# Attention on raw-semaphore engines: PSUM bank assignment and cross-engine ordering of the probability transposes, value mixing and score matmuls

A Trainium2 kernel in raw Bass, reviewed for correctness before it was run.

## The reference

~~~python
import math
import jax, jax.numpy as jnp
from jax import lax
import numpy as np
D_MODEL = 2048
BATCH = 1
SEQ = 512
DEPTH = 1
D_MIX = D_MODEL
POOL_WIDTH = D_MIX // 2
SSM_WIDTH = D_MIX - POOL_WIDTH
POOL_WINDOWS = (2, 4, 8, 16)
N_POOL_GROUPS = len(POOL_WINDOWS)
POOL_GROUP = POOL_WIDTH // N_POOL_GROUPS
SSM_GROUP = 16
N_SSM_GROUPS = SSM_WIDTH // SSM_GROUP
SSM_STATE = 64
PLE_DIM = 256
EPS = 1e-6
DT_MIN = 1e-3
DT_MAX = 1e-1
A_RE_MAX = -1e-4
def rmsnorm(x, gain):
    x32 = x.astype(jnp.float32)
    y = x32 * lax.rsqrt(jnp.mean(x32 * x32, axis=-1, keepdims=True) + EPS)
    return (y * gain.astype(jnp.float32)).astype(x.dtype)
def pool_mixer(u, w_pool, pool_scale):
    B, L, _ = u.shape
    ug = u.astype(jnp.float32).reshape(B, L, N_POOL_GROUPS, POOL_GROUP)
    t = jnp.arange(L)
    outs = []
    for g, w in enumerate(POOL_WINDOWS):
        v = ug[:, :, g]
        cs = jnp.cumsum(v, axis=1)
        lagged = jnp.pad(cs, ((0, 0), (w, 0), (0, 0)))[:, :L]
        count = jnp.minimum(t + 1, w).astype(jnp.float32)[None, :, None]
        outs.append((cs - lagged) / count - v)
    pooled = jnp.stack(outs, axis=2)
    mixed = jnp.einsum('blgc,gcd->blgd', pooled, w_pool.astype(jnp.float32))
    out = mixed.reshape(B, L, POOL_WIDTH) * pool_scale.astype(jnp.float32)
    return out.astype(u.dtype)
def _scan_combine(e1, e2):
    ar1, ai1, br1, bi1 = e1
    ar2, ai2, br2, bi2 = e2
    ar = ar2 * ar1 - ai2 * ai1
    ai = ar2 * ai1 + ai2 * ar1
    br = ar2 * br1 - ai2 * bi1 + br2
    bi = ar2 * bi1 + ai2 * br1 + bi2
    return (ar, ai, br, bi)
def ssm_mixer(u, a_re, a_im, log_dt, b_re, b_im, c_re, c_im, d_skip, w_glu):
    B, L, _ = u.shape
    f32 = jnp.float32
    u32 = u.astype(f32).reshape(B, L, N_SSM_GROUPS, SSM_GROUP)
    lam_re = jnp.minimum(a_re.astype(f32), A_RE_MAX)
    lam_im = a_im.astype(f32)
    dt = jnp.exp(log_dt.astype(f32))[:, None]
    mag = jnp.exp(lam_re * dt)
    ang = lam_im * dt
    ab_re = mag * jnp.cos(ang)
    ab_im = mag * jnp.sin(ang)
    den = lam_re * lam_re + lam_im * lam_im
    n_re = ab_re - 1.0
    n_im = ab_im
    q_re = (n_re * lam_re + n_im * lam_im) / den
    q_im = (n_im * lam_re - n_re * lam_im) / den
    br = b_re.astype(f32)
    bi = b_im.astype(f32)
    bb_re = q_re[..., None] * br - q_im[..., None] * bi
    bb_im = q_re[..., None] * bi + q_im[..., None] * br
    bu_re = jnp.einsum('blgc,gnc->blgn', u32, bb_re)
    bu_im = jnp.einsum('blgc,gnc->blgn', u32, bb_im)
    shp = (1, L, N_SSM_GROUPS, SSM_STATE)
    a_re_t = jnp.broadcast_to(ab_re[None, None], shp)
    a_im_t = jnp.broadcast_to(ab_im[None, None], shp)
    _, _, s_re, s_im = lax.associative_scan(
        _scan_combine, (a_re_t, a_im_t, bu_re, bu_im), axis=1)
    y = (jnp.einsum('blgn,gcn->blgc', s_re, c_re.astype(f32))
         - jnp.einsum('blgn,gcn->blgc', s_im, c_im.astype(f32))
         + d_skip.astype(f32).reshape(N_SSM_GROUPS, SSM_GROUP) * u32)
    y = y.reshape(B, L, SSM_WIDTH)
    g = jax.nn.gelu(y)
    hg = g @ w_glu.astype(f32)
    out = hg[..., :SSM_WIDTH] * jax.nn.sigmoid(hg[..., SSM_WIDTH:])
    return out.astype(u.dtype)
def first_inputs(seed: int = 0) -> dict:
    key = jax.random.key(seed)
    ks = jax.random.split(key, 20)
    f32 = jnp.float32
    n = lambda k, shape, s: jax.random.normal(k, shape, f32) * s
    x = jax.random.normal(ks[0], (BATCH, SEQ, D_MODEL), f32)
    p = jax.random.normal(ks[1], (DEPTH, BATCH, SEQ, PLE_DIM), f32)
    norm_gain = 1.0 + n(ks[2], (DEPTH, D_MODEL), 0.02)
    w_in = n(ks[3], (DEPTH, D_MODEL, 2 * D_MIX), D_MODEL ** -0.5)
    w_pool = n(ks[4], (DEPTH, N_POOL_GROUPS, POOL_GROUP, POOL_GROUP), POOL_GROUP ** -0.5)
    pool_scale = 1.0 + n(ks[5], (DEPTH, POOL_WIDTH), 0.02)
    a_re = -0.5 + n(ks[6], (DEPTH, N_SSM_GROUPS, SSM_STATE), 0.01)
    a_im = (math.pi * jnp.arange(SSM_STATE, dtype=f32))[None, None, :] + n(
        ks[7], (DEPTH, N_SSM_GROUPS, SSM_STATE), 0.01)
    log_dt = jax.random.uniform(ks[8], (DEPTH, N_SSM_GROUPS), f32,
                                math.log(DT_MIN), math.log(DT_MAX))
    b_scale = (2.0 * SSM_GROUP) ** -0.5
    b_re = n(ks[9], (DEPTH, N_SSM_GROUPS, SSM_STATE, SSM_GROUP), b_scale)
    b_im = n(ks[10], (DEPTH, N_SSM_GROUPS, SSM_STATE, SSM_GROUP), b_scale)
    c_scale = SSM_STATE ** -0.5
    c_re = n(ks[11], (DEPTH, N_SSM_GROUPS, SSM_GROUP, SSM_STATE), c_scale)
    c_im = n(ks[12], (DEPTH, N_SSM_GROUPS, SSM_GROUP, SSM_STATE), c_scale)
    d_skip = n(ks[13], (DEPTH, SSM_WIDTH), 1.0)
    w_glu = n(ks[14], (DEPTH, SSM_WIDTH, 2 * SSM_WIDTH), SSM_WIDTH ** -0.5)
    w_out = n(ks[15], (DEPTH, D_MIX, D_MODEL), D_MIX ** -0.5)
    w_ple = n(ks[16], (DEPTH, PLE_DIM, D_MODEL), PLE_DIM ** -0.5)
    w_ple_gate = n(ks[17], (DEPTH, D_MODEL, D_MODEL), D_MODEL ** -0.5)
    final_gain = 1.0 + n(ks[18], (D_MODEL,), 0.02)
    return {"x": x, "p": p, "norm_gain": norm_gain, "w_in": w_in, "w_pool": w_pool,
            "pool_scale": pool_scale, "a_re": a_re, "a_im": a_im, "log_dt": log_dt,
            "b_re": b_re, "b_im": b_im, "c_re": c_re, "c_im": c_im, "d_skip": d_skip,
            "w_glu": w_glu, "w_out": w_out, "w_ple": w_ple, "w_ple_gate": w_ple_gate,
            "final_gain": final_gain}
def first_block(x, p, norm_gain, w_in, w_pool, pool_scale, a_re, a_im, log_dt, b_re, b_im,
              c_re, c_im, d_skip, w_glu, w_out, w_ple, w_ple_gate, final_gain):
    h = x
    for i in range(DEPTH):
        hn = rmsnorm(h, norm_gain[i])
        proj = hn @ w_in[i]
        pool_in = proj[..., :POOL_WIDTH]
        pool_gate = proj[..., POOL_WIDTH:2 * POOL_WIDTH]
        ssm_in = proj[..., 2 * POOL_WIDTH:2 * POOL_WIDTH + SSM_WIDTH]
        ssm_gate = proj[..., 2 * POOL_WIDTH + SSM_WIDTH:]
        ya = pool_mixer(pool_in, w_pool[i], pool_scale[i]) * jax.nn.silu(pool_gate)
        yb = ssm_mixer(ssm_in, a_re[i], a_im[i], log_dt[i], b_re[i], b_im[i],
                       c_re[i], c_im[i], d_skip[i], w_glu[i]) * jax.nn.silu(ssm_gate)
        h = h + jnp.concatenate([ya, yb], axis=-1) @ w_out[i]
        h = h + (p[i] @ w_ple[i]) * jax.nn.sigmoid(h @ w_ple_gate[i])
    return rmsnorm(h, final_gain)
HEAD_DIM = 128
N_HEADS_TOTAL = D_MODEL // HEAD_DIM
N_HEADS_A = N_HEADS_TOTAL // 2
N_HEADS_B = N_HEADS_TOTAL - N_HEADS_A
DIFF_QK_DIM = HEAD_DIM // 2
WIDTH_A = N_HEADS_A * HEAD_DIM
WIDTH_B = N_HEADS_B * HEAD_DIM
MIX_WIDTH = WIDTH_A + WIDTH_B
IN_PROJ_WIDTH = 3 * WIDTH_A + 3 * WIDTH_B
DILATED_PATTERNS = ((128, 1), (512, 4), (2048, 16))
D_FF = -(-8 * D_MODEL // (3 * 256)) * 256
ROPE_THETA = 10000.0
RMS_EPS = 1e-6
Q_BLOCK = 128
def rmsnorm_2(x, g):
    xf = x.astype(jnp.float32)
    y = xf * lax.rsqrt(jnp.mean(xf * xf, axis=-1, keepdims=True) + RMS_EPS)
    return (y * g.astype(jnp.float32)).astype(x.dtype)
def rope(x, positions):
    e = x.shape[-1]
    half = e // 2
    inv = ROPE_THETA ** (-jnp.arange(half, dtype=jnp.float32) / half)
    ang = positions.astype(jnp.float32)[..., None] * inv
    ang = ang.reshape(ang.shape[:2] + (1,) * (x.ndim - 3) + (half,))
    cos, sin = jnp.cos(ang), jnp.sin(ang)
    xf = x.astype(jnp.float32)
    x1, x2 = xf[..., :half], xf[..., half:]
    return jnp.concatenate([x1 * cos - x2 * sin, x2 * cos + x1 * sin], axis=-1).astype(x.dtype)
def dilated_window_attention(q, k, v, window, dilation):
    B, S, H, E = q.shape
    n = window // dilation
    L = S // dilation
    nblk = -(-L // n)
    Lp = nblk * n
    def to_blocks(a):
        a = a.reshape(B, L, dilation, H, E)
        a = jnp.pad(a, ((0, 0), (0, Lp - L), (0, 0), (0, 0), (0, 0)))
        return a.reshape(B, nblk, n, dilation, H, E)
    def with_prev(a):
        prev = jnp.pad(a, ((0, 0), (1, 0), (0, 0), (0, 0), (0, 0), (0, 0)))[:, :-1]
        return jnp.concatenate([prev, a], axis=2)
    qb = to_blocks(q)
    kc = with_prev(to_blocks(k))
    vc = with_prev(to_blocks(v))
    s = jnp.einsum('bnqrhe,bnkrhe->bnrhqk', qb, kc).astype(jnp.float32)
    qi = jnp.arange(n)[:, None]
    kj = jnp.arange(2 * n)[None, :]
    dist = qi + n - kj
    band = (dist >= 0) & (dist <= n)
    blk = jnp.arange(nblk)[:, None, None]
    mask = band[None] & ((blk > 0) | (kj[None] >= n))
    s = jnp.where(mask[None, :, None, None], s, -jnp.inf)
    m = jnp.max(s, axis=-1, keepdims=True)
    p = jnp.exp(s - m)
    den = jnp.sum(p, axis=-1)
    o = jnp.einsum('bnrhqk,bnkrhe->bnqrhe', p, vc.astype(jnp.float32))
    o = o / den.transpose(0, 1, 4, 2, 3)[..., None]
    lse = (m[..., 0] + jnp.log(den)).transpose(0, 1, 4, 2, 3)
    o = o.reshape(B, Lp, dilation, H, E)[:, :L].reshape(B, S, H, E)
    lse = lse.reshape(B, Lp, dilation, H)[:, :L].reshape(B, S, H)
    return o, lse
def dilated_mixture_attention(q, k, v):
    outs, lses = [], []
    for window, dilation in DILATED_PATTERNS:
        o, lse = dilated_window_attention(q, k, v, window, dilation)
        outs.append(o)
        lses.append(lse)
    w = jax.nn.softmax(jnp.stack(lses, axis=0), axis=0)
    return jnp.sum(w[..., None] * jnp.stack(outs, axis=0), axis=0)
def differential_attention(q, k, v, lam):
    B, S, _, H, e = q.shape
    n_q = S // Q_BLOCK
    q_blocks = q.reshape(B, n_q, Q_BLOCK, 2, H, e).transpose(1, 0, 2, 3, 4, 5)
    kpos = jnp.arange(S)
    vf = v.astype(jnp.float32)
    def one_block(args):
        bi, qblk = args
        s = jnp.einsum('bqmhe,bkmhe->bmhqk', qblk, k).astype(jnp.float32)
        qpos = bi * Q_BLOCK + jnp.arange(Q_BLOCK)
        causal = kpos[None, :] <= qpos[:, None]
        s = jnp.where(causal, s, -jnp.inf)
        a = jax.nn.softmax(s, axis=-1)
        attn = a[:, 0] - lam * a[:, 1]
        return jnp.einsum('bhqk,bkhe->bqhe', attn, vf)
    out = lax.map(one_block, (jnp.arange(n_q), q_blocks))
    return out.transpose(1, 0, 2, 3, 4).reshape(B, S, H, v.shape[-1])
def second_inputs(seed: int = 0) -> dict:
    key = jax.random.key(seed)
    ks = jax.random.split(key, 20)
    f32 = jnp.float32
    def nrm(k, shape, scale):
        return jax.random.normal(k, shape, f32) * scale
    def gain(k):
        return 1.0 + nrm(k, (DEPTH, D_MODEL), 0.05)
    x = jax.random.normal(ks[0], (BATCH, SEQ, D_MODEL), f32)
    c = jax.random.normal(ks[1], (BATCH, D_MODEL), f32)
    offset = jax.random.randint(ks[2], (BATCH, 1), 0, 4096, dtype=jnp.int32)
    positions = offset + jnp.arange(SEQ, dtype=jnp.int32)[None, :]
    return {
        "x": x,
        "c": c,
        "positions": positions,
        "w_ada": nrm(ks[3], (DEPTH, D_MODEL, 6 * D_MODEL), 0.5 * D_MODEL ** -0.5),
        "b_ada": nrm(ks[4], (DEPTH, 6 * D_MODEL), 0.02),
        "g_pre_attn": gain(ks[5]),
        "w_in": nrm(ks[6], (DEPTH, D_MODEL, IN_PROJ_WIDTH), D_MODEL ** -0.5),
        "g_out_a": 1.0 + nrm(ks[7], (DEPTH, HEAD_DIM), 0.05),
        "lambda_q1": nrm(ks[8], (DEPTH, DIFF_QK_DIM), 0.1),
        "lambda_k1": nrm(ks[9], (DEPTH, DIFF_QK_DIM), 0.1),
        "lambda_q2": nrm(ks[10], (DEPTH, DIFF_QK_DIM), 0.1),
        "lambda_k2": nrm(ks[11], (DEPTH, DIFF_QK_DIM), 0.1),
        "g_subln_b": 1.0 + nrm(ks[12], (DEPTH, HEAD_DIM), 0.05),
        "w_out": nrm(ks[13], (DEPTH, MIX_WIDTH, D_MODEL), MIX_WIDTH ** -0.5),
        "g_post_attn": gain(ks[14]),
        "g_pre_ffn": gain(ks[15]),
        "w_gate": nrm(ks[16], (DEPTH, D_MODEL, D_FF), D_MODEL ** -0.5),
        "w_up": nrm(ks[17], (DEPTH, D_MODEL, D_FF), D_MODEL ** -0.5),
        "w_down": nrm(ks[18], (DEPTH, D_FF, D_MODEL), D_FF ** -0.5),
        "g_post_ffn": gain(ks[19]),
    }
def second_block(x, c, positions, w_ada, b_ada, g_pre_attn, w_in, g_out_a,
              lambda_q1, lambda_k1, lambda_q2, lambda_k2, g_subln_b, w_out,
              g_post_attn, g_pre_ffn, w_gate, w_up, w_down, g_post_ffn):
    B, S, _ = x.shape
    scale_a = HEAD_DIM ** -0.5
    scale_b = DIFF_QK_DIM ** -0.5
    for l in range(DEPTH):
        lambda_init = 0.8 - 0.6 * math.exp(-0.3 * l)
        mod = jax.nn.silu(c) @ w_ada[l] + b_ada[l]
        sh_a, sc_a, gt_a, sh_f, sc_f, gt_f = [m[:, None, :] for m in jnp.split(mod, 6, axis=-1)]
        h = rmsnorm_2(x, g_pre_attn[l]) * (1.0 + sc_a) + sh_a
        proj = h @ w_in[l]
        qa, ka, va, qb, kb, vb = jnp.split(proj, 6, axis=-1)
        qa = rope(qa.reshape(B, S, N_HEADS_A, HEAD_DIM), positions) * scale_a
        ka = rope(ka.reshape(B, S, N_HEADS_A, HEAD_DIM), positions)
        va = va.reshape(B, S, N_HEADS_A, HEAD_DIM)
        oa = dilated_mixture_attention(qa, ka, va).astype(x.dtype)
        oa = rmsnorm_2(oa, g_out_a[l])
        qb = rope(qb.reshape(B, S, 2, N_HEADS_B, DIFF_QK_DIM), positions) * scale_b
        kb = rope(kb.reshape(B, S, 2, N_HEADS_B, DIFF_QK_DIM), positions)
        vb = vb.reshape(B, S, N_HEADS_B, HEAD_DIM)
        lam = (jnp.exp(jnp.sum(lambda_q1[l].astype(jnp.float32) * lambda_k1[l].astype(jnp.float32)))
               - jnp.exp(jnp.sum(lambda_q2[l].astype(jnp.float32) * lambda_k2[l].astype(jnp.float32)))
               + lambda_init)
        ob = differential_attention(qb, kb, vb, lam).astype(x.dtype)
        ob = rmsnorm_2(ob, g_subln_b[l]) * (1.0 - lambda_init)
        mix = jnp.concatenate([oa.reshape(B, S, WIDTH_A), ob.reshape(B, S, WIDTH_B)], axis=-1)
        x = x + gt_a * rmsnorm_2(mix @ w_out[l], g_post_attn[l])
        h = rmsnorm_2(x, g_pre_ffn[l]) * (1.0 + sc_f) + sh_f
        f = (jax.nn.silu(h @ w_gate[l]) * (h @ w_up[l])) @ w_down[l]
        x = x + gt_f * rmsnorm_2(f, g_post_ffn[l])
    return x
def setup_inputs(seed=0):
    out = dict(first_inputs(seed))
    for name, value in second_inputs(seed + 1).items():
        if name != "x":
            out[name + "_2"] = value
    return out
def reference(
    x, p, norm_gain, w_in, w_pool, pool_scale, a_re, a_im, log_dt, b_re, b_im, c_re, c_im,
    d_skip, w_glu, w_out, w_ple, w_ple_gate, final_gain, c_2, positions_2, w_ada_2, b_ada_2,
    g_pre_attn_2, w_in_2, g_out_a_2, lambda_q1_2, lambda_k1_2, lambda_q2_2, lambda_k2_2,
    g_subln_b_2, w_out_2, g_post_attn_2, g_pre_ffn_2, w_gate_2, w_up_2, w_down_2, g_post_ffn_2,
):
    x = first_block(
        x, p, norm_gain, w_in, w_pool, pool_scale, a_re, a_im, log_dt, b_re, b_im, c_re, c_im,
        d_skip, w_glu, w_out, w_ple, w_ple_gate, final_gain,
    )
    return second_block(
        x, c_2, positions_2, w_ada_2, b_ada_2, g_pre_attn_2, w_in_2, g_out_a_2, lambda_q1_2,
        lambda_k1_2, lambda_q2_2, lambda_k2_2, g_subln_b_2, w_out_2, g_post_attn_2, g_pre_ffn_2,
        w_gate_2, w_up_2, w_down_2, g_post_ffn_2,
    )
_drawn_inputs = setup_inputs
def setup_inputs(seed=0):
    import zlib
    import numpy as np
    out = dict(_drawn_inputs(seed))
    spreads = {}
    factors = {'norm_gain': 5.49,
     'pool_scale': 8.0,
     'a_re': 64.0,
     'a_im': 41.984,
     'log_dt': 42.064,
     'b_re': 59.024,
     'b_im': 59.128,
     'c_re': 59.432,
     'c_im': 58.4,
     'final_gain': 2.741,
     'g_pre_attn_2': 3.83,
     'g_out_a_2': 22.126,
     'lambda_k1_2': 4.821,
     'lambda_q2_2': 64.0,
     'lambda_k2_2': 64.0,
     'g_subln_b_2': 24.564,
     'g_post_attn_2': 10.019,
     'g_pre_ffn_2': 2.985,
     'g_post_ffn_2': 11.849,
     'w_ple_gate': 2.99}
    for name, (base, spread) in spreads.items():
        noise = np.random.default_rng([zlib.crc32(name.encode()), seed]).standard_normal(out[name].shape)
        drawn = base * np.exp(spread * noise) if base else spread * noise
        out[name] = __import__('jax').numpy.asarray(drawn.astype(out[name].dtype))
    for name, factor in factors.items():
        out[name] = (out[name] * factor).astype(out[name].dtype)
    return out
~~~

## The kernel before

This version passed the check below.

Parts that the change does not touch are left out, as marked.

~~~python
import concourse.bass as bass
from concourse import mybir
from contextlib import ExitStack
import numpy as np
FP32 = mybir.dt.float32
FP32R = mybir.dt.float32r
I32 = mybir.dt.int32
ALU = mybir.AluOpType
ACT = mybir.ActivationFunctionType
AX = mybir.AxisListType
P = 128
S = 512
D = 2048
DT = D // P
TILES = 16
EPS = 1e-6
N_HEADS = 16
SSM_GROUPS, SSM_C, SSM_N = 64, 16, 64
MIX_TILES = 8
FF_TILES = 44
FF_CHUNK = 4
FF_CHUNKS = FF_TILES // FF_CHUNK
U_IN, U_GLU = 0, 32
U_OUT = U_GLU + 8
U_PLE = U_OUT + DT
U_PG = U_PLE + 2
U_QKV = U_PG + DT
U_OUT2 = U_QKV + 3 * N_HEADS
U_FFN = U_OUT2 + DT
FFN_UNITS = 2 * FF_CHUNK + 4
UNITS = U_FFN + FF_CHUNKS * FFN_UNITS
O_IN, O_GLU = 0, 32
O_OUT = O_GLU + 16
O_PLE = O_OUT + DT
O_PG = O_PLE + DT
O_QKV = O_PG + DT
O_OUT2 = O_QKV + 3 * N_HEADS
O_FFN = O_OUT2 + DT
FFN_OUTS = 2 * FF_CHUNK + DT
READ0 = 4
X_IN, X_GLU = 0, DT
X_OUT = X_GLU + MIX_TILES
X_PLE = X_OUT + DT
X_PG = X_PLE + 2
X_QKV = X_PG + DT
X_OUT2 = X_QKV + DT
X_FFN = X_OUT2 + DT
X_HID = X_FFN + DT
ADA_BLOCKS, ADA_W = 8, 1536
ADA_T = ADA_W // P
V_G1, V_GF, V_GPRE, V_GPOST, V_GPF, V_GPOF = (i * DT for i in range(6))
V_PS = 6 * DT
V_DS = V_PS + MIX_TILES
V_GOA = V_DS + MIX_TILES
V_GSB = V_GOA + 1
V_BADA = V_GSB + 1
V_C = V_BADA + 6 * DT
V_W = V_C + DT
C_ID, C_ONE = 0, P
C_INVA, C_INVB, C_SGA, C_SGB, C_PAR, C_HALF, C_EPS, C_HPI = 256, 257, 258, 259, 260, 262, 263, 264
C_RC = 265
C_IOTA = C_RC + 64
C_BAND = C_IOTA + 32
C_MAGIC = C_BAND + 31
C_W = C_MAGIC + 2
MAGIC = 12582912.0
TWO_PI = 6.283185307179586
PI_IN = 3.1415925
PI2_HI = 6.28125
PI2_MID = 2029.0 / 2 ** 20
PI2_LO = TWO_PI - PI2_HI - PI2_MID
LAMBDA_INIT = 0.2
BLK = [0, P, 3 * P, 6 * P]
NEG = -1.0e30
def build(nc, w_units, w_ada, x_t, p_t, vec_d, con_d, mask_d, ssm_par, ssm_b, ssm_c, w_pool_d,
          lam_d, pos_d, out_d, x2_d, x3_d):
    base = (nc.sbuf_base + 31) // 32 * 32
    def at(name, off, shape, dt=FP32):
        return nc.alloc_sbuf_tensor_at(name, shape, dt, offset=base + off)
    K = 1024
    RAW = at("RAW", 0, [P, 2, TILES * P])
    WH = at("WH", 16 * K, [P, 2, TILES * P], FP32R)
    WL = at("WL", 32 * K, [P, 2, TILES * P], FP32R)
    ADA = at("ADA", 48 * K, [P, 2, ADA_W])
    ADACC = at("ADACC", 60 * K, [P, ADA_W])
    X0 = 66 * K
    XH = at("XH", X0, [P, DT, S], FP32R)
    XL = at("XL", X0 + 32 * K, [P, DT, S], FP32R)
    SQ = at("SQ", X0, [P, DT, S])
    B0 = X0 + 64 * K
    XV = at("XV", B0, [P, DT, S])
    SQ1 = at("SQ1", B0 + 32 * K, [P, DT, S])
    PROJ = at("PROJ", B0, [P, 2 * DT, S])
    RES = at("RES", B0, [P, DT, S])
    BB = at("BB", B0 + 32 * K, [P, DT, S])
    T0 = B0 + 64 * K
    CON = at("CON", T0, [P, C_W])
    VEC = at("VEC", T0 + 1600, [P, V_W])
    MOD = at("MOD", T0 + 2528, [P, 6 * DT])
    RSTD = at("RSTD", T0 + 2912, [P, S])
    SIG = at("SIG", T0 + 4960, [P, 2, S])
    PART3 = at("PART3", 64 * K, [P, S])
    TMP = at("TMP", T0 + 9056, [P, S])
    SM1 = at("SM1", T0 + 11104, [P, 128])
    assert base + T0 + 11104 + 512 <= nc.sbuf_usable_end
    IDENT = CON[:, C_ID:C_ID + P]
    ONES = CON[:, C_ONE:C_ONE + P]
    CS = SM1[:, 0:DT]
    PARTS = [TMP[:, :], SIG[:, 0, :], SIG[:, 1, :], PART3[:, :]]
    PA = at("PA", X0, [P, 2, 16 + S])
    PB = at("PB", X0 + 4224, [P, 2, 16 + S])
    PC = at("PC", X0 + 8448, [P, 2, 16])
    PL = at("PL", X0 + 9 * K, [P, MIX_TILES, S])
    WPOOL = at("WPOOL", X0 + 25 * K, [P, 4, 2, 256])
    BT = at("BT", X0, [P, 8, 2, 2, P])
    CW = at("CW", X0 + 16 * K, [P, SSM_GROUPS, 2, 32])
    F0 = at("F0", X0 + 32 * K, [P, 2, S])
    FK = at("FK", X0 + 36 * K, [P, 2, S])
    TIME = at("TIME", X0 + 40 * K, [P, S])
    SP = at("SP", X0 + 44 * K, [P, 20, SSM_GROUPS])
    G0 = X0 + 49 * K
    BIN = at("BIN", G0, [P, 2, 1024])
    BF = at("BF", G0 + 8 * K, [P, 1024])
    BTMP = at("BTMP", 60 * K, [P, 1024])
    FR = at("FR", G0, [P, 2, S])
    SIN = at("SIN", G0 + 4 * K, [P, 2, S])
    COS = at("COS", G0 + 8 * K, [P, S])
    RR = at("RR", G0 + 10 * K, [P, 2, S])
    COS1 = at("COS1", 60 * K, [P, S])
    Z1 = at("Z1", 62 * K, [P, S])
    Z2 = at("Z2", 64 * K, [P, S])
    ROPE = at("ROPE", 48 * K, [P, 4, S])
    MASK = at("MASK", 56 * K, [P, 3, S])
    POSI = at("POSI", X0, [P, S], I32)
    RT = at("RT", X0 + 2 * K, [P, 6, S])
    LAMV = at("LAMV", X0 + 16 * K, [P, 4, 64])
    QR = at("QR", B0, [P, S])
    KR = at("KR", B0 + 2 * K, [P, S])
    VT = at("VT", B0 + 4 * K, [P, S])
    VS = at("VS", B0 + 6 * K, [P, 4, P])
    SMX = at("SMX", B0 + 8 * K, [P, 2, 10 * P])
    PT = at("PT", B0 + 18 * K, [P, 10 * P])
    RT2 = at("RT2", B0 + 23 * K, [P, S])
    SML = at("SML", B0 + 25 * K, [P, 64])
    FH = at("FH", B0 + 32 * K, [P, FF_CHUNK, S], FP32R)
    FL = at("FL", B0 + 40 * K, [P, FF_CHUNK, S], FP32R)
    FV = at("FV", B0 + 48 * K, [P, S])
    def f32(ap):
        return ap.bitcast(FP32)
    def row(t, i):
        return t[:, bass.ds(i, 1), :].rearrange("p a n -> p (a n)")
    with ExitStack() as ctx:
        PS = ctx.enter_context(nc.psum_tensor("PS", [P, 8, S], FP32))
        def sem(name):
            return ctx.enter_context(nc.semaphore(name))
# ... lines 156 to 174 left out
        saved, save_go, misc_loaded, rope_v, rope_a, lam_v, lam_a = (
            sem(n) for n in ("saved", "save_go", "misc_loaded", "rope_v", "rope_a", "lam_v", "lam_a"))
        rope_ready, vt_ready, vtr_done, vs_ready, qk_done = (
            sem(n) for n in ("rope_ready", "vt_ready", "vtr_done", "vs_ready", "qk_done"))
        nm_ready, p_ready, pw_ready, tp_done, pt_ready, pv_done, mix_ready = (
            sem(n) for n in ("nm_ready", "p_ready", "pw_ready", "tp_done", "pt_ready", "pv_done", "mix_ready"))
        hsq_ready, hsum_done, hstd_ready, hrec_ready, hb_done, hb_used = (
            sem(n) for n in ("hsq_ready", "hsum_done", "hstd_ready", "hrec_ready", "hb_done", "hb_used"))
# ... lines 183 to 193 left out
        def frac(gp, g, slot):
            gp.wait_ge(turn_ready, g + 1)
            if not isinstance(g, int) or g >= 2:
                gp.wait_ge(trig_ready, g - 1)
            gp.tensor_tensor(FR[:, slot, :], F0[:, slot, :], FK[:, slot, :], ALU.subtract).then_inc(frac_ready, 1)
        def rotate_back_sin(gp, g, slot):
            gp.wait_ge(r_ready, g + 1)
            if not isinstance(g, int) or g >= 1:
                gp.wait_ge(y_done, g)
            gp.tensor_tensor(Z2[:, :], RR[:, slot, :], SIN[:, slot, :], ALU.mult).then_inc(z2_ready, 1)
# ... lines 204 to 215 left out
            ada_loads(2, 62)
            gp.wait_ge(out_read, READ0 + O_GLU)
            gp.dma_start(WPOOL[:, :, :, :], w_pool_d).then_inc(pool_loaded, 16)
            gp.dma_start(SP[:, 0:3, :], ssm_par).then_inc(ssm_loaded, 16)
            gp.dma_start(BIN[:, :, :], ssm_b).then_inc(ssm_loaded, 16)
            gp.wait_ge(prm_v, 4)
            gp.dma_start(BIN[:, :, :], ssm_c).then_inc(cw_loaded, 16)
            frac(gp, 0, 0)
            frac(gp, 1, 1)
            for j in range(2):
                rotate_back_sin(gp, j, j)
                frac(gp, j + 2, j)
            with gp.Fori(1, SSM_GROUPS // 2 - 1) as i:
                for j in range(2):
                    rotate_back_sin(gp, 2 * i + j, j)
                    frac(gp, 2 * i + j + 2, j)
            for j in range(2):
                rotate_back_sin(gp, SSM_GROUPS - 2 + j, j)
            ada_loads(64, 64)
        def rms_sqrt(act, n, scale):
            act.wait_ge(ms_ready, n)
            act.activation(RSTD[:, :], PS[:, 6, :], ACT.Sqrt, bias=CON[:, C_EPS:C_EPS + 1],
                           scale=scale).then_inc(sd_ready, 1)
        def step_units(act, prep_hi, unit0, out0, units):
            with act.Fori(0, units // 2) as i:
                for s in range(2):
                    prep_hi(unit0 // 2 + i + (s + 1) // 2, (s + 1) % 2)
                    act.wait_ge(out_done, out0 + 2 * i + s + 1)
        def modulated_hi(act, n, gain, shift):
            act.wait_ge(src_ready, n)
            for t in range(DT):
                act.wait_ge(x_freed, 2 + t if n == 5 else 2 + DT + t)
                act.activation(XH[:, t, :], mod_tile(n, t), ACT.Identity,
                               bias=MOD[:, shift + t:shift + t + 1]).then_inc(xh_ready, 1)
        def mod_tile(n, t):
            return (BB if n == 5 else RES)[:, t, :]
        def act_attention(act, prep_hi):
            def exps(h, kind):
                act.wait_ge(nm_ready, h + 1)
                maps = 1 if kind == "A" else 2
                scale = P ** -0.5 if kind == "A" else 64 ** -0.5
                for m in range(maps):
                    for b in range(4):
                        w = (b + 1) * P
                        blk = SMX[:, m, BLK[b]:BLK[b] + w]
                        col = 4 * m + b
                        kw = {} if kind == "A" else {"accum_out": SML[:, 16 + col:17 + col]}
                        ins = act.activation(blk, blk, ACT.Exp, bias=SML[:, 8 + col:9 + col],
                                             scale=scale, **kw)
                ins.then_inc(p_ready, 1)
            def pt_copies(h, prev):
                if prev:
                    act.wait_ge(pv_done, h)
                for b in range(4):
                    act.wait_ge(tp_done, 4 * h + b + 1)
                    w = (b + 1) * P
                    act.activation(PT[:, BLK[b]:BLK[b] + w], PS[:, 2 + b % 2, 0:w], ACT.Copy)\
                       .then_inc(pt_ready, 1)
            def v_copy(h, prev):
                if prev:
                    act.wait_ge(pv_done, h)
                act.wait_ge(vtr_done, h + 1)
                act.activation(VS[:, :, :], PS[:, 7, :].rearrange("p (a n) -> p a n", a=4), ACT.Copy)\
                   .then_inc(vs_ready, 1)
            def step(i, c, prev, second=False):
                h = 2 * i + c
                half, o = U_QKV // 2 + 3 * i, O_QKV + 3 * h
                for k in range(3):
                    u = 3 * c + k
                    prep_hi(half + (u + 1) // 2, (u + 1) % 2)
                    if k == 0 and prev:
                        exps(h - 1, prev)
                    act.wait_ge(out_done, o + k + 1)
                if prev:
                    pt_copies(h - 1, not second)
                v_copy(h, prev)
            step(0, 0, None)
            step(0, 1, "A", True)
            with act.Fori(1, 4) as i:
                step(i, 0, "A")
                step(i, 1, "A")
            step(4, 0, "A")
            step(4, 1, "B")
            with act.Fori(5, 8) as i:
                step(i, 0, "B")
                step(i, 1, "B")
            exps(15, "B")
            for h in range(N_HEADS):
                if h == N_HEADS - 1:
                    pt_copies(15, True)
                if h >= 2:
                    act.wait_ge(hsum_done, h - 1)
                act.wait_ge(mix_ready, h + 1)
                act.activation(SIG[:, h % 2, :], BB[:, h, :], ACT.Square).then_inc(hsq_ready, 1)
        @block.scalar
        def _(act):
            for c in range(4):
                act.dma_start(XV[:, 4 * c:4 * c + 4, :], x_t[:, 4 * c:4 * c + 4, :]).then_inc(x_loaded[c], 16)
            def prep_hi(half, slot):
                act.wait_ge(raw_loaded[slot], 16 * (half + 1))
                act.activation(WH[:, slot, :], RAW[:, slot, :], ACT.Copy).then_inc(hi_ready, 1)
            def split_hi(n, srcs):
                act.wait_ge(src_ready, n)
                for t, src in enumerate(srcs):
                    act.activation(XH[:, t, :], src, ACT.Copy).then_inc(xh_ready, 1)
            def squares(n, src, dst):
                act.wait_ge(src_ready, n)
                for c in range(4):
                    act.activation(dst[:, 4 * c:4 * c + 4, :], src[:, 4 * c:4 * c + 4, :], ACT.Square)\
                       .then_inc(sq_ready, 1)
            act.wait_ge(con_loaded, 32)
            act.activation(CS, VEC[:, V_C:V_C + DT], ACT.Silu).then_inc(cs_ready, 1)
            for c in range(4):
                act.wait_ge(x_loaded[c], 16)
                act.activation(SQ1[:, 4 * c:4 * c + 4, :], XV[:, 4 * c:4 * c + 4, :], ACT.Square)\
                   .then_inc(sq_ready, 1)
                for t in range(4 * c, 4 * c + 4):
                    act.activation(XH[:, t, :], XV[:, t, :], ACT.Copy, scale=VEC[:, V_G1 + t:V_G1 + t + 1])\
                       .then_inc(xh_ready, 1)
            prep_hi(0, 0)
            rms_sqrt(act, 1, 1.0 / D)
            step_units(act, prep_hi, U_IN, O_IN, 32)
            act.wait_ge(out_read, READ0 + O_GLU)
            act.activation(PROJ[:, 8:16, :], PROJ[:, 8:16, :], ACT.Silu).then_inc(gates_ready, 1)
            act.activation(PROJ[:, 24:32, :], PROJ[:, 24:32, :], ACT.Silu).then_inc(gates_ready, 1)
            act.wait_ge(prm_v, 1)
            act.activation(SP[:, 3, :], SP[:, 2, :], ACT.Exp).then_inc(prm_a, 1)
            act.wait_ge(prm_v, 2)
            act.activation(SP[:, 5, :], SP[:, 4, :], ACT.Exp).then_inc(prm_a, 1)
            act.wait_ge(prm_v, 3)
            act.activation(SP[:, 8, :], SP[:, 7, :], ACT.Sin)
# ... lines 347 to 357 left out
            def turns(g, slot):
                act.activation(F0[:, slot, :], TIME[:, :], ACT.Copy, scale=SP[:, 18, bass.ds(g, 1)])
                act.drain()
                act.activation(FK[:, slot, :], F0[:, slot, :], ACT.Identity, bias=CON[:, C_MAGIC:C_MAGIC + 1])
# ... lines 362 to 379 left out
            for t in range(8):
                act.activation(XH[:, t, :], PROJ[:, t, :], ACT.Copy).then_inc(xh_ready, 1)
            with act.Fori(0, 4) as i:
                for s in range(2):
# ... lines 384 to 388 left out
            for t in range(8):
                act.activation(XH[:, t, :], PROJ[:, 16 + t, :], ACT.Copy).then_inc(xh_ready, 1)
            for t in range(8):
                act.activation(XH[:, 8 + t, :], PROJ[:, t, :], ACT.Copy).then_inc(xh_ready, 1)
            act.wait_ge(x_ready, X_PLE)
            act.dma_start(BB[:, :, :], x_t).then_inc(xre_loaded, 16)
# ... lines 395 to 398 left out
            for t in range(2):
                act.activation(XH[:, t, :], SIG[:, t, :], ACT.Copy).then_inc(xh_ready, 1)
            for s in range(2):
                prep_hi(U_PLE // 2 + (s + 1) // 2, (s + 1) % 2)
# ... lines 403 to 434 left out
            for t in range(DT):
                act.wait_ge(hb_used, t + 1)
                act.activation(XH[:, t, :], BB[:, t, :], ACT.Copy).then_inc(xh_ready, 1)
            act.wait_ge(x_ready, X_FFN)
            act.dma_start(BB[:, :, :], x2_d).then_inc(xre_loaded, 16)
# ... lines 440 to 447 left out
            def ffn(c, last):
                u, o = U_FFN // 2 + FFN_UNITS // 2 * c, O_FFN + FFN_OUTS * c
                for k in range(FFN_UNITS):
                    if not (last and k == FFN_UNITS - 1):
                        prep_hi(u + (k + 1) // 2, (k + 1) % 2)
                    if k < 2 * FF_CHUNK:
# ... lines 454 to 472 left out
        def _(pe):
            def products(slot, tiles, rh, rl, bank, x0):
                n = len(tiles)
                for k, (w, x) in enumerate(tiles):
                    pe.wait_ge(x_ready, x0 + x + 1)
                    wh = WH[:, slot, w * P:(w + 1) * P]
                    wl = WL[:, slot, w * P:(w + 1) * P]
                    pe.matmul(PS[:, bank, :], wh, rh[:, x, :], start=k == 0, stop=False)
                    pe.matmul(PS[:, bank, :], wh, rl[:, x, :], start=False, stop=False)
                    ins = pe.matmul(PS[:, bank, :], wl, rh[:, x, :], start=False, stop=k == n - 1)
                ins.then_inc(out_done, 1)
            FULL = [(k, k) for k in range(TILES)]
# ... lines 485 to 511 left out
                g, m = t // 2, t % 2
                if m == 0:
                    pe.wait_ge(pooled_ready, g + 1)
                if t >= 4:
                    pe.wait_ge(mixed_read, t - 3)
                for k in range(2):
                    ins = pe.matmul(PS[:, 2 + t % 4, :], WPOOL[:, g, k, m * P:(m + 1) * P],
                                    PL[:, 2 * g + k, :], start=k == 0, stop=k == 1)
                ins.then_inc(mixed_done, 1)
            for v in range(2):
                pe.wait_ge(bf_ready, v + 1)
                for t in range(8):
                    ins = pe.transpose(PS[:, 4 * (v % 2) + t // 4 + 2 * 0, (t % 4) * P:(t % 4 + 1) * P],
                                       BF[:, t * P:(t + 1) * P], IDENT)
                ins.then_inc(bt_done, 1)
            pe.wait_ge(bt_ready, 1)
            def drive(g):
                t, j = g // 8, g % 8
                q, par, bank = j // 2 * 32, j % 2, 4 + 2 * (g % 2)
                if g >= 2:
                    pe.wait_ge(vw_read, g - 1)
                for v in range(2):
                    ins = pe.matmul(PS[:, bank + v, :], BT[q:q + 32, t, par, v, :], PROJ[q:q + 32, t, :],
                                    start=True, stop=True)
                ins.then_inc(vw_done, 1)
            def readout(g):
                t, j = g // 8, g % 8
                q, par = j // 2 * 32, j % 2
                pe.wait_ge(z_ready, g + 1)
                pe.wait_ge(z2_ready, g + 1)
                if j == 0 and t >= 2:
                    pe.wait_ge(y_read, t - 1)
                for v, z in enumerate((Z1, Z2)):
                    ins = pe.matmul(PS[q:q + 32, t % 2, :], CW[:, g, v, :], z[:, :],
                                    start=par == 0 and v == 0, stop=par == 1 and v == 1,
                                    skip_group_check=True)
                ins.then_inc(y_done, 1)
            drive(0)
            for g in range(SSM_GROUPS):
                if g + 1 < SSM_GROUPS:
                    drive(g + 1)
                readout(g)
            halves = [[(8 * h + k, k) for k in range(8)] for h in range(2)]
            with pe.Fori(0, 4) as i:
                for s in range(2):
                    unit(U_GLU + 2 * i + s, s, O_GLU + 2 * (2 * i + s), halves, 2 * s, 4, X_GLU)
            with_ada(U_OUT, O_OUT, DT, 4, X_OUT)
            eights = [[(2 * m + k, k) for k in range(2)] for m in range(8)]
            for s in range(2):
                pe.wait_ge(lo_ready, U_PLE + s + 1)
                for m in range(8):
                    pe.wait_ge(out_read, READ0 + O_PLE + 8 * s + m - 3)
                    products(s, eights[m], XH, XL, m % 4, X_PLE)
            with_ada(U_PG, O_PG, DT, 6, X_PG)
            ones_sum(2)
            ones_sum(3)
            def scores(h, kind):
                pe.wait_ge(rope_ready, h + 1)
                pe.wait_ge(vs_ready, h + 1)
                maps = 1 if kind == "A" else 2
                for m in range(maps):
                    lo, hi = (0, P) if kind == "A" else (64 * m, 64 * m + 64)
                    for b in range(4):
                        w = (b + 1) * P
                        bank, c = (2 + 3 * m, BLK[b]) if b < 2 else (1 + 3 * m + b, 0)
                        ins = pe.matmul(PS[:, bank, c:c + w], QR[lo:hi, b * P:(b + 1) * P], KR[lo:hi, 0:w],
                                        start=True, stop=True, skip_group_check=True)
                ins.then_inc(qk_done, 1)
            def values_turned(h):
                pe.wait_ge(vt_ready, h + 1)
                for b in range(4):
                    ins = pe.transpose(PS[:, 7, b * P:(b + 1) * P], VT[:, b * P:(b + 1) * P], IDENT)
                ins.then_inc(vtr_done, 1)
            def weighted(h):
                pe.wait_ge(pw_ready, h + 1)
                def turn(b):
                    for k in range(b + 1):
                        ins = pe.transpose(PS[:, 2 + b % 2, k * P:(k + 1) * P],
                                           SMX[:, 0, BLK[b] + k * P:BLK[b] + (k + 1) * P], IDENT)
                    ins.then_inc(tp_done, 1)
                def mix(b):
                    pe.wait_ge(pt_ready, 4 * h + b + 1)
                    for k in range(b + 1):
                        c = BLK[b] + k * P
                        ins = pe.matmul(PS[:, 4, b * P:(b + 1) * P], VS[:, k, :], PT[:, c:c + P],
                                        start=k == 0, stop=k == b, skip_group_check=True)
                    return ins
                turn(0)
                turn(1)
                mix(0)
                turn(2)
                mix(1)
                turn(3)
                mix(2)
                mix(3).then_inc(pv_done, 1)
            def head(i, c, kind, prev):
                h = 2 * i + c
                for k in range(3):
                    s = (3 * c + k) % 2
                    unit(U_QKV + 3 * h + k, s, O_QKV + 3 * h + k, [FULL], s, 2, X_QKV)
                if prev:
                    weighted(h - 1)
                values_turned(h)
                if prev:
                    pe.wait_ge(mix_ready, h)
                scores(h, kind)
            head(0, 0, "A", False)
            head(0, 1, "A", True)
            with pe.Fori(1, 4) as i:
                head(i, 0, "A", True)
                head(i, 1, "A", True)
            head(4, 0, "B", True)
            head(4, 1, "B", True)
            with pe.Fori(5, 8) as i:
                head(i, 0, "B", True)
                head(i, 1, "B", True)
            pe.wait_ge(out_read, READ0 + O_OUT2)
            for h in range(N_HEADS):
                if h == N_HEADS - 1:
                    weighted(15)
                pe.wait_ge(hsq_ready, h + 1)
                pe.matmul(PS[0:N_HEADS, 0, :], CON[:, C_BAND + 15 - h:C_BAND + 31 - h], SIG[:, h % 2, :],
                          start=h == 0, stop=h == N_HEADS - 1).then_inc(hsum_done, 1)
            pe.wait_ge(hrec_ready, 1)
            for h in range(N_HEADS):
                if h >= 2:
                    pe.wait_ge(hb_used, h - 1)
                pe.matmul(PS[:, 3 + h % 2, :], CON[0:N_HEADS, C_ID + h:C_ID + h + 1].to_broadcast([N_HEADS, P]),
                          TMP[0:N_HEADS, :], start=True, stop=True).then_inc(hb_done, 1)
            with pe.Fori(0, DT // 2) as i:
                for s in range(2):
                    unit(U_OUT2 + 2 * i + s, s, O_OUT2 + 2 * i + s, [FULL], s, 2, X_OUT2)
            ones_sum(4)
            ones_sum(5)
            down = [[(4 * m + k, k) for k in range(FF_CHUNK)] for m in range(4)]
            with pe.Fori(0, FF_CHUNKS) as c:
                u, o = U_FFN + FFN_UNITS * c, O_FFN + FFN_OUTS * c
                for k in range(2 * FF_CHUNK):
                    unit(u + k, k % 2, o + k, [FULL], k % 4, 4, X_FFN)
                for k in range(4):
                    unit(u + 2 * FF_CHUNK + k, k % 2, o + 2 * FF_CHUNK + 4 * k, down, 0, 4,
                         X_HID + FF_CHUNK * c, FH, FL)
            ones_sum(6)
        @block.vector
        def _(v):
            def prep_lo(n, slot):
                v.wait_ge(hi_ready, n + 1)
                v.tensor_tensor(WL[:, slot, :], RAW[:, slot, :], f32(WH[:, slot, :]), ALU.subtract)\
                 .then_inc(lo_ready, 1)
            def split_lo(x0, srcs):
                for t, src in enumerate(srcs):
                    v.wait_ge(xh_ready, x0 + t + 1)
                    v.tensor_tensor(XL[:, t, :], src, f32(XH[:, t, :]), ALU.subtract).then_inc(x_ready, 1)
            def square_sum(c, src):
                v.tensor_reduce(PARTS[c], src[:, 4 * c:4 * c + 4, :].rearrange("p t n -> p n t"), AX.X, ALU.add)\
                 .then_inc(ss_ready, 1)
            def rms(n, src):
                for c in range(4):
                    v.wait_ge(sq_ready, 4 * (n - 1) + c + 1)
                    square_sum(c, src)
                v.wait_ge(sd_ready, n)
                v.reciprocal(RSTD[:, :], RSTD[:, :])
                v.drain()
            def ada_chunk(blk, k):
                slot = k % 2
                if k:
                    v.drain()
                v.wait_ge(ada_loaded[slot], 16 * (8 * blk + k // 2 + 1))
                c = CS[:, k:k + 1]
                if k == 0:
                    ins = v.tensor_scalar(ADACC[:, :], ADA[:, slot, :], c, None, ALU.mult)
                else:
                    ins = v.scalar_tensor_tensor(out=ADACC[:, :], in0=ADA[:, slot, :], scalar=c,
                                                 in1=ADACC[:, :], op0=ALU.mult, op1=ALU.add)
                ins.then_inc(ada_used, 1)
            def with_ada(unit0, out0, units, blk0, evac):
# ... lines 688 to 749 left out
            def sp(i):
                return SP[:, i, :]
            def tt(o, a, b, op):
                v.drain()
                return v.tensor_tensor(o, a, b, op)
            def ts(o, a, s1, s2, op0, op1=ALU.bypass):
                v.drain()
                return v.tensor_scalar(o, a, s1, s2, op0, op1)
            def stt(o, a, s, b, op0, op1):
                v.drain()
                return v.scalar_tensor_tensor(out=o, in0=a, scalar=s, in1=b, op0=op0, op1=op1)
            v.memset(CW[:, :, :, :], 0.0)
            v.wait_ge(ssm_loaded, 32)
# ... lines 763 to 766 left out
            def reduced(o, a, k):
# ... lines 768 to 771 left out
                stt(o, k, -PI2_LO, o, ALU.mult, ALU.add)
                return ts(o, o, PI_IN, -PI_IN, ALU.min, ALU.max)
            reduced(sp(7), sp(6), sp(10)).then_inc(prm_v, 1)
            v.wait_ge(prm_a, 3)
# ... lines 776 to 800 left out
            def groups(ap):
                return ap.rearrange("p (g c) -> p g c", c=SSM_C)
            def per_group(i):
                return SP[:, i, :].unsqueeze(2).broadcast_to([P, SSM_GROUPS, SSM_C])
            for n, (s0, s1, b0, b1) in enumerate(((14, 16, 0, 1), (17, 15, 1, 0))):
                if n:
# ... lines 807 to 844 left out
            def tile_of_groups(t, par, first):
                for j in range(8):
                    cos = COS if j % 2 == 0 else COS1
                    group(8 * t + j, j % 2, cos)
                    rotate_back(8 * t + j, j % 2, cos, not (first and j == 0))
                v.wait_ge(y_done, 8 * t + 8)
                v.scalar_tensor_tensor(out=row(PROJ, t), in0=row(PROJ, t), scalar=VEC[:, bass.ds(V_DS + t, 1)],
# ... lines 852 to 933 left out
            v.wait_ge(saved, 16)
            def rope(psum, dst, kind):
                cos, sin = (ROPE[:, 0, :], ROPE[:, 1, :]) if kind == "A" else (ROPE[:, 2, :], ROPE[:, 3, :])
                r = 64 if kind == "A" else 32
                v.tensor_tensor(TMP[:, :], psum, cos, ALU.mult)
                for a in range(0, P, 2 * r):
# ... lines 940 to 942 left out
                v.drain()
                return v.tensor_tensor(dst[:, :], TMP[:, :], RT2[:, :], ALU.add)
            def maxima(h, kind):
                v.drain()
                v.wait_ge(qk_done, h + 1)
                v.memset(SML[:, 40:41], 0.0)
                maps = 1 if kind == "A" else 2
                mask = 1 if kind == "A" else 2
                for m in range(maps):
                    for b in range(4):
                        w = (b + 1) * P
                        bank, c = (2 + 3 * m, BLK[b]) if b < 2 else (1 + 3 * m + b, 0)
                        v.tensor_tensor_reduce(SMX[:, m, BLK[b]:BLK[b] + w], PS[:, bank, c:c + w],
                                               MASK[:, mask, S - w:S], 1.0, NEG, ALU.add, ALU.max,
                                               SML[:, 4 * m + b:4 * m + b + 1])
                scale = P ** -0.5 if kind == "A" else 64 ** -0.5
                v.drain()
                v.tensor_scalar(SML[:, 8:8 + 4 * maps], SML[:, 0:4 * maps], -scale, None, ALU.mult)\
                 .then_inc(nm_ready, 1)
            def weights(h, kind):
                v.wait_ge(p_ready, h + 1)
                if kind == "A":
                    for b in range(4):
                        w = (b + 1) * P
                        blk = SMX[:, 0, BLK[b]:BLK[b] + w]
                        v.tensor_tensor_reduce(blk, blk, MASK[:, 0, S - w:S], 1.0, 0.0, ALU.mult, ALU.add,
                                               SML[:, 16 + b:17 + b])
# ... lines 970 to 972 left out
                    for b in range(4):
                        blk = SMX[:, 0, BLK[b]:BLK[b] + (b + 1) * P]
                        ins = v.tensor_scalar(blk, blk, SML[:, 24 + b:25 + b], None, ALU.mult)
                else:
# ... lines 977 to 980 left out
                    for b in range(4):
                        blk = SMX[:, 1, BLK[b]:BLK[b] + (b + 1) * P]
                        v.tensor_scalar(blk, blk, SML[:, 28 + b:29 + b], None, ALU.mult)
                    v.drain()
                    for b in range(4):
                        b0 = SMX[:, 0, BLK[b]:BLK[b] + (b + 1) * P]
                        b1 = SMX[:, 1, BLK[b]:BLK[b] + (b + 1) * P]
                        ins = v.scalar_tensor_tensor(out=b0, in0=b0, scalar=SML[:, 24 + b:25 + b], in1=b1,
                                                     op0=ALU.mult, op1=ALU.add)
                ins.then_inc(pw_ready, 1)
            def mix_out(h):
                v.wait_ge(pv_done, h + 1)
                v.tensor_copy(row(BB, h), PS[:, 4, :]).then_inc(mix_ready, 1)
            def head(i, c, kind, prev):
                h = 2 * i + c
                if prev:
                    maxima(h - 1, prev)
                for k in range(3):
                    slot = (3 * c + k) % 2
# ... lines 1000 to 1002 left out
                    if k == 0:
                        rope(PS[:, slot, :], QR, kind)
                        if prev:
                            weights(h - 1, prev)
                    elif k == 1:
                        rope(PS[:, slot, :], KR, kind).then_inc(rope_ready, 1)
                    else:
                        if prev:
                            v.wait_ge(vtr_done, h)
                        v.tensor_copy(VT[:, :], PS[:, slot, :]).then_inc(vt_ready, 1)
                        v.drain().then_inc(out_read, 1)
                if prev:
                    mix_out(h - 1)
            head(0, 0, "A", None)
# ... lines 1017 to 1068 left out
            def ffn(c, last):
                u, o = U_FFN + FFN_UNITS * c, O_FFN + FFN_OUTS * c
                for k in range(FFN_UNITS):
                    if not (last and k == FFN_UNITS - 1):
                        prep_lo(u + k + 1, (k + 1) % 2)
                    if k < 2 * FF_CHUNK:
# ... lines 1075 to 1103 left out
def constants():
# ... lines 1105 to 1124 left out
    mask = np.stack([count, np.where(count > 0, 0.0, NEG), np.where(dist >= 0, 0.0, NEG)], 1)
    return con, mask.astype(np.float32)
def tiles(w):
    k, n = w.shape
    return w.reshape(k // P, P, n // P, P).transpose(2, 1, 0, 3)
def columns(v):
    return v.reshape(-1, P).T
def laid_out(a):
    w_in = tiles(a["w_in"][0])
# ... lines 1134 to 1155 left out
    def twice(x, y):
        return np.concatenate([x, y], 0)
    are, aim = a["a_re"][0].T, a["a_im"][0].T
    par = np.stack([twice(are, are), twice(aim, aim), np.broadcast_to(a["log_dt"][0], (P, SSM_GROUPS))], 1)
# ... lines 1160 to 1162 left out
    con, mask = constants()
    return [
        ("w_units", units), ("w_ada", ada),
        ("x_t", a["x"][0].T.reshape(DT, P, S).transpose(1, 0, 2)),
# ... lines 1167 to 1174 left out
def kernel(**inputs):
# ... lines 1176 to 1179 left out
    for name, value in laid_out({k: np.asarray(v) for k, v in inputs.items()}):
        value = np.ascontiguousarray(value)
        arrays[name + "_dram"] = value
        args.append(nc.dram_tensor(name + "_dram", value.shape, mybir.dt.from_np(value.dtype),
                                   kind="ExternalInput").ap())
    out = nc.dram_tensor("out_dram", (P, DT, S), FP32, kind="ExternalOutput").ap()
    x2 = nc.dram_tensor("x2_dram", (P, DT, S), FP32).ap()
    x3 = nc.dram_tensor("x3_dram", (P, DT, S), FP32).ap()
    build(nc, *args, out, x2, x3)
    r = run_bass_kernel_spmd(nc, [arrays], core_ids=[0])
    y = r.results[0]["out_dram"]
    return np.ascontiguousarray(y.transpose(2, 1, 0).reshape(1, S, D))
~~~

## The change

The change takes stalls off the tensor engine in the per-head attention pipeline. The transposes of the previous head's probabilities get four separate PSUM banks (`TURN_BANK`), so all four blocks can be turned at once after the second projection of the current head. ScalarE then copies them out while TensorE runs the third projection. The waits inside `scores` move to the first matmul that touches the bank each one protects, so score matmuls into free banks start earlier.

~~~diff
--- before.py
+++ after.py
@@ -71,8 +71,9 @@
 PI2_LO = TWO_PI - PI2_HI - PI2_MID
 LAMBDA_INIT = 0.2
 BLK = [0, P, 3 * P, 6 * P]
 NEG = -1.0e30
+TURN_BANK = [2, 3, 5, 6]
 def build(nc, w_units, w_ada, x_t, p_t, vec_d, con_d, mask_d, ssm_par, ssm_b, ssm_c, w_pool_d,
           lam_d, pos_d, out_d, x2_d, x3_d):
     base = (nc.sbuf_base + 31) // 32 * 32
     def at(name, off, shape, dt=FP32):
@@ -268,9 +269,9 @@
                     act.wait_ge(pv_done, h)
                 for b in range(4):
                     act.wait_ge(tp_done, 4 * h + b + 1)
                     w = (b + 1) * P
-                    act.activation(PT[:, BLK[b]:BLK[b] + w], PS[:, 2 + b % 2, 0:w], ACT.Copy)\
+                    act.activation(PT[:, BLK[b]:BLK[b] + w], PS[:, TURN_BANK[b], 0:w], ACT.Copy)\
                        .then_inc(pt_ready, 1)
             def v_copy(h, prev):
                 if prev:
                     act.wait_ge(pv_done, h)
@@ -284,11 +285,11 @@
                     u = 3 * c + k
                     prep_hi(half + (u + 1) // 2, (u + 1) % 2)
                     if k == 0 and prev:
                         exps(h - 1, prev)
+                    if k == 2 and prev:
+                        pt_copies(h - 1, not second)
                     act.wait_ge(out_done, o + k + 1)
-                if prev:
-                    pt_copies(h - 1, not second)
                 v_copy(h, prev)
             step(0, 0, None)
             step(0, 1, "A", True)
             with act.Fori(1, 4) as i:
@@ -564,58 +565,54 @@
                     products(s, eights[m], XH, XL, m % 4, X_PLE)
             with_ada(U_PG, O_PG, DT, 6, X_PG)
             ones_sum(2)
             ones_sum(3)
-            def scores(h, kind):
+            def scores(h, kind, prev):
                 pe.wait_ge(rope_ready, h + 1)
-                pe.wait_ge(vs_ready, h + 1)
                 maps = 1 if kind == "A" else 2
                 for m in range(maps):
                     lo, hi = (0, P) if kind == "A" else (64 * m, 64 * m + 64)
                     for b in range(4):
                         w = (b + 1) * P
                         bank, c = (2 + 3 * m, BLK[b]) if b < 2 else (1 + 3 * m + b, 0)
+                        if bank == 4 and prev:
+                            pe.wait_ge(mix_ready, h)
+                        if bank == 7:
+                            pe.wait_ge(vs_ready, h + 1)
                         ins = pe.matmul(PS[:, bank, c:c + w], QR[lo:hi, b * P:(b + 1) * P], KR[lo:hi, 0:w],
                                         start=True, stop=True, skip_group_check=True)
                 ins.then_inc(qk_done, 1)
             def values_turned(h):
                 pe.wait_ge(vt_ready, h + 1)
                 for b in range(4):
                     ins = pe.transpose(PS[:, 7, b * P:(b + 1) * P], VT[:, b * P:(b + 1) * P], IDENT)
                 ins.then_inc(vtr_done, 1)
-            def weighted(h):
+            def weights_turned(h):
                 pe.wait_ge(pw_ready, h + 1)
-                def turn(b):
+                for b in range(4):
                     for k in range(b + 1):
-                        ins = pe.transpose(PS[:, 2 + b % 2, k * P:(k + 1) * P],
+                        ins = pe.transpose(PS[:, TURN_BANK[b], k * P:(k + 1) * P],
                                            SMX[:, 0, BLK[b] + k * P:BLK[b] + (k + 1) * P], IDENT)
                     ins.then_inc(tp_done, 1)
-                def mix(b):
+            def weighted(h):
+                for b in range(4):
                     pe.wait_ge(pt_ready, 4 * h + b + 1)
                     for k in range(b + 1):
                         c = BLK[b] + k * P
                         ins = pe.matmul(PS[:, 4, b * P:(b + 1) * P], VS[:, k, :], PT[:, c:c + P],
                                         start=k == 0, stop=k == b, skip_group_check=True)
-                    return ins
-                turn(0)
-                turn(1)
-                mix(0)
-                turn(2)
-                mix(1)
-                turn(3)
-                mix(2)
-                mix(3).then_inc(pv_done, 1)
+                ins.then_inc(pv_done, 1)
             def head(i, c, kind, prev):
                 h = 2 * i + c
                 for k in range(3):
                     s = (3 * c + k) % 2
                     unit(U_QKV + 3 * h + k, s, O_QKV + 3 * h + k, [FULL], s, 2, X_QKV)
+                    if prev and k == 1:
+                        weights_turned(h - 1)
                 if prev:
                     weighted(h - 1)
                 values_turned(h)
-                if prev:
-                    pe.wait_ge(mix_ready, h)
-                scores(h, kind)
+                scores(h, kind, prev)
             head(0, 0, "A", False)
             head(0, 1, "A", True)
             with pe.Fori(1, 4) as i:
                 head(i, 0, "A", True)
@@ -627,8 +624,9 @@
                 head(i, 1, "B", True)
             pe.wait_ge(out_read, READ0 + O_OUT2)
             for h in range(N_HEADS):
                 if h == N_HEADS - 1:
+                    weights_turned(15)
                     weighted(15)
                 pe.wait_ge(hsq_ready, h + 1)
                 pe.matmul(PS[0:N_HEADS, 0, :], CON[:, C_BAND + 15 - h:C_BAND + 31 - h], SIG[:, h % 2, :],
                           start=h == 0, stop=h == N_HEADS - 1).then_inc(hsum_done, 1)
~~~

## The check

The check is the build for the chip, then a run in the instruction-level simulator with its race detector on. The run must end, and the outputs must be finite and agree with the reference within bounds. The ways it can end:

A. it passes
B. a data race: two accesses to the same memory (SBUF, PSUM or DRAM) that nothing orders, a PSUM bank conflict among them
C. a semaphore race: a wait that different increments can meet, or an increment or clear that is not ordered with a wait and can change what the wait sees
D. deadlock or hang: instructions wait on each other for ever, whether the build finds the cycle, the simulator stops, or the run times out
E. NaN or inf turns up in an output or on the way
F. wrong values: finite, but they differ from the reference by more than the check allows
G. a read of memory that was never written or still holds another tile's data, or an access out of bounds
H. the build refuses the kernel: no space, an operand or instruction that the hardware rules do not allow, or a check of the builder such as low-precision accumulation
I. the chip stops the program with an error

## The review, before the run

The main risk is that banks 5 and 6 gain a new use and two waits move. The banks come first, then the order of waits on each engine.

**Banks 2, 3, 5, 6, turns of head h-1.** PE writes them after `pe.wait_ge(pw_ready, h + 1)`, called with h-1. That increment follows `maxima(h-1)` on VectorE and, through `p_ready`, `exps(h-1)` on ScalarE. Every earlier PSUM read by either engine is therefore ordered before the turns, including the `rms_sqrt` read of bank 6 and any ADA evacuation. Each block b has its own bank, so PE never writes the bank ScalarE is copying. The PSUM page of the Trainium skill makes same-bank, same-quadrant overlap an error, and none arises here. Copy widths 128, 256, 384 and 512 equal the columns transposed.

**Reuse by `scores(h)`.** Bank 2 takes b=0 and 1, bank 3 takes b=2, bank 4 takes b=3; kind B adds 5, 6 and 7. `weighted(h-1)` precedes it on PE and waits for `pt_ready` up to 4(h-1)+4, so all four copies have left banks 2, 3, 5 and 6.

**Bank 4.** Only m=0, b=3 gives bank 4, since m=1 gives 5, 5, 6, 7. `if bank == 4 and prev` waits `mix_ready >= h`, which `mix_out(h-1)` raises. The next mix into bank 4 follows `pw_ready`, after the maxima have read the scores.

**Bank 7 and VS, the least trusted place.** Kind A no longer waits on `vs_ready` at all. `values_turned(h+1)` overwrites bank 7, and `weighted(h)` reads VS. ScalarE issues `v_copy(h)` before `pt_copies(h)`, and `weighted(h)` waits on the latter's `pt_ready`; `values_turned(h+1)` comes after that on PE. A later increment covering earlier work on the same engine is already relied on: `exps` and `scores` increment only on their last instruction. Kind B writes bank 7 only after `vs_ready >= h+1`.

**Deadlock, head h.**
- PE: unit 0, unit 1, wait `pw_ready`, four turns, unit 2, wait `pt_ready`, mix, turn V, scores.
- ScalarE: prep, `exps(h-1)`, out 0; prep, out 1; prep, `pt_copies(h-1)`, out 2; `v_copy(h)`.
- VectorE: `maxima(h-1)`, Q rope, `weights(h-1)`, K rope, V copy, `mix_out(h-1)`.

`weights(h-1)` needs only `exps(h-1)` and unit 0's output, both available before PE blocks. The turns no longer wait for copies between blocks, so `tp_done` reaches 4h before unit 2. ScalarE's k=2 `prep_hi` precedes `pt_copies`, so the next low split is not starved. Unit 2 needs its low half and, as two-bank rotation implies, the release of unit 0's bank; neither needs `pt_copies`. `mix_out(h-1)` needs `pv_done`, which follows. No cycle.

**Counts.** `tp_done` and `pt_ready` still rise by four per head, 64 in all. `pv_done` still rises once per head, because its `then_inc` sits after the b loop. The first head has no previous head. `pt_copies(0, False)` skips the `pv_done` wait, rightly. Each semaphore moved here has one incrementing engine.

**SBUF reuse.** PT is overwritten only after `pv_done >= h-1`, and VS only after `pv_done >= h`. SMX is rewritten by `maxima(h)` after `qk_done >= h+1`, which follows `weights_turned(h-1)` on PE. QR and KR keep `rope_ready` and `qk_done`.

**Tail.** Head 15 calls `weights_turned(15)` and `weighted(15)` while bank 0 holds the open head-sum group; the turns touch other banks. Banks 3 and 4 are reused for broadcasts after `pt_ready` and `mix_ready` are satisfied, and bank 6 by `ones_sum(4)` after that.

**Accumulation and numerics.** Each mix column group in bank 4 finishes before the next starts, and the operands and arithmetic are unchanged. The bank indices are Python integers, so the new conditions resolve while the program is built.

The left-out body of `unit` is the remaining uncertainty, but its calls are unchanged.

Chances: A 93%, B 3%, C 1%, D 1%, E 0.3%, F 0.8%, G 0.4%, H 0.4%, I 0.1%.

Forecast: A.

## The result

The version passed the check.

## Why

The version passed. The printed lines give an order for the turns, copies and scores that the change moved in the per-head pipeline.

**Four turn banks.** `weights_turned(h - 1)` now transposes all four blocks with no wait between them. This holds because `TURN_BANK = [2, 3, 5, 6]` gives each block its own bank. ScalarE reads a bank only after `act.wait_ge(tp_done, 4 * h + b + 1)`. Had the old index `2 + b % 2` stayed, block 2 would have overwritten block 0 in bank 2 with nothing making TensorE wait for the copy. Had bank 4 been in the list for block 1, 2 or 3, `weighted` could have mixed over a block not yet copied, since its first matmul waits for block 0's `pt_ready` alone.

**Turns after the scores.** Kind B scores of head h-1 occupy banks 2 to 7. `pe.wait_ge(pw_ready, h + 1)`, called with h-1, comes after `maxima(h-1)` has read them, because `exps` waits for `nm_ready` and `weights` waits for `p_ready`.

**Scores after the copies.** `weighted(h-1)` precedes `scores(h)` on TensorE and waits for all four `pt_ready` counts. Banks 2, 3, 5 and 6 are therefore free by then.

**Bank 4.** `mix_out(h-1)` comes after the VT copy on VectorE, so `vt_ready` does not protect it. The line `if bank == 4 and prev` does, with `mix_ready >= h`. Block 3 of the first map lands in bank 4 for both kinds, so the wait occurs in every head that has a previous one. Without it, scores would overwrite the mix while VectorE could still be reading it.

**Bank 7 and VS.** Kind B waits for `vs_ready` before its first write to bank 7. Kind A never uses bank 7 for scores and has lost the explicit wait. For kind A the order comes from ScalarE's program. `v_copy(h)` ends one step, and `pt_copies(h)` comes in the next step, after `exps(h)`. `weighted(h)` waits for the `pt_ready` of those copies before it reads VS, and `values_turned(h+1)` follows on TensorE. If `v_copy(h)` were moved after `pt_copies(h)`, this chain would order neither access.

**Progress.** In code order, TensorE reaches the `pw_ready` wait after units 0 and 1. On VectorE, `weights(h-1)` sits after the first rope, which needs only unit 0. Turns placed before unit 0 would have TensorE waiting for `weights(h-1)`, while VectorE waited for unit 0 behind those turns. On ScalarE, `pt_copies` stands after the third `prep_hi`, and unit 2's high half was made at `k == 1` of the same step.

**Counts.** `tp_done` and `pt_ready` still gain four per head. `pv_done` gains one, because its `then_inc` sits after the block loop.

None of these slips was run. The pass does not show how close any order is, nor whether the kernel got faster. The bodies of `unit` and of VectorE's per-unit waits are left out, so the release of banks 0 and 1 rests on their being unchanged and on the pass.

## On a chip

The kind A path relies on a later ScalarE increment covering the earlier `v_copy` write to VS. The Trainium skill's PSUM page says ScalarE's queue is strict FIFO and that an engine-attached increment fires on that instruction's completion, but nothing shown measures this exact pattern on a chip. No chip run is shown, so speed and freedom from bank collisions there are not run.

## The review in hindsight

The forecast was right. The deciding step was naming "Bank 7 and VS, the least trusted place" and noticing that "Kind A no longer waits on `vs_ready` at all". The review then closed the gap from program order: `v_copy(h)` comes before `pt_copies(h)` on ScalarE, and TensorE waits for the latter's `pt_ready` before it reads VS or turns the next V.

It also supported the indirect order from code that had already passed: `exps` and `scores` increment only on their last instruction, and their consumers use all the earlier results. That is better ground than trusting the deleted wait to have been redundant.

The bank table for `scores` was worked out block by block, which showed that the `mix_ready` wait fires for both kinds and the `vs_ready` wait for kind B alone. The deadlock trace listed all three engines in code order. The dependence on the left-out `unit` was stated. No real flaw stands out.

## What to carry to other kernels

When a semaphore wait is narrowed to one bank or one case, list every buffer that the old wait protected, and for each case that no longer waits find another chain from the earlier access to the later one that conflicts with it, be it writer to reader or reader to next writer. When a turn-and-copy pair is split so that all the turns run first, each block in flight needs its own PSUM bank (or at least its own quadrant of one) unless it has columns of its own there and its copy waits for the last turn into that bank and quadrant, and that bank or quadrant must be clear of both the earlier and the later users. Then place the moved wait in each engine's program and check that its producer needs nothing that the waiting engine issues after the wait.
